# A change to a kernel

A Trainium2 kernel in Tile for eight cores. Each change is traced through the code before it is run; then its result is given, and at the end why.

## The inputs

From the reference program:

~~~python
D_MODEL = 1024
BATCH = 1
SEQ = 1024
DEPTH = 2
N_META = 16
CHUNK = 64
Q_BLOCK = 128
MIX_WIDTH = D_MODEL
LRU_WIDTH = MIX_WIDTH // 2
LRU_BLOCKS = 8
LRU_BLOCK_DIM = LRU_WIDTH // LRU_BLOCKS
LRU_CONV = 4
LRU_C = 8.0
ATT_WIDTH = MIX_WIDTH - LRU_WIDTH
DIFF_HEADS = 4
DIFF_HEAD_DIM = ATT_WIDTH // (2 * DIFF_HEADS)
V_HEAD_DIM = 2 * DIFF_HEAD_DIM
ROPE_THETA = 10000.0
D_FF = 3 * D_MODEL
FFN_CONV = 3
NORM_EPS = 1e-6
SUBLN_EPS = 1e-5
IN_WIDTH = 2 * LRU_WIDTH + 3 * ATT_WIDTH
NEG_INF = -1e30
kernel_name = "hymba_rglru_diffattn_convffn"
_drawn_inputs = setup_float32
def setup_float32(seed: int = 0) -> dict:
    key = jax.random.key(0)
    ks = jax.random.split(key, 26)
    f32 = jnp.float32
    L = DEPTH
    def nrm(k, shape, scale):
        return jax.random.normal(k, shape, f32) * scale
    def gain(k, shape):
        return 1.0 + 0.02 * jax.random.normal(k, shape, f32)
    u = jax.random.uniform(ks[13], (L, LRU_WIDTH), f32, 0.9, 0.999)
    s = u ** (1.0 / LRU_C)
    a_param = jnp.log(s) - jnp.log1p(-s)
    return {
        "x": nrm(ks[0], (BATCH, SEQ, D_MODEL), 1.0),
        "meta_tokens": nrm(ks[1], (N_META, D_MODEL), 1.0),
        "ln_mix_pre": gain(ks[2], (L, D_MODEL)),
        "ln_mix_post": gain(ks[3], (L, D_MODEL)),
        "ln_ffn_pre": gain(ks[4], (L, D_MODEL)),
        "ln_ffn_post": gain(ks[5], (L, D_MODEL)),
        "w_in": nrm(ks[6], (L, D_MODEL, IN_WIDTH), D_MODEL ** -0.5),
        "lru_conv_w": nrm(ks[7], (L, LRU_CONV, LRU_WIDTH), LRU_CONV ** -0.5),
        "lru_conv_b": nrm(ks[8], (L, LRU_WIDTH), 0.01),
        "lru_wa": nrm(ks[9], (L, LRU_BLOCKS, LRU_BLOCK_DIM, LRU_BLOCK_DIM), LRU_BLOCK_DIM ** -0.5),
        "lru_ba": nrm(ks[10], (L, LRU_BLOCKS, LRU_BLOCK_DIM), 0.01),
        "lru_wx": nrm(ks[11], (L, LRU_BLOCKS, LRU_BLOCK_DIM, LRU_BLOCK_DIM), LRU_BLOCK_DIM ** -0.5),
        "lru_bx": nrm(ks[12], (L, LRU_BLOCKS, LRU_BLOCK_DIM), 0.01),
        "lru_a_param": a_param,
        "lru_out_norm": gain(ks[14], (L, LRU_WIDTH)),
        "lam_q1": nrm(ks[15], (L, DIFF_HEAD_DIM), 0.1),
        "lam_k1": nrm(ks[16], (L, DIFF_HEAD_DIM), 0.1),
        "lam_q2": nrm(ks[17], (L, DIFF_HEAD_DIM), 0.1),
        "lam_k2": nrm(ks[18], (L, DIFF_HEAD_DIM), 0.1),
        "diff_subln": gain(ks[19], (L, V_HEAD_DIM)),
        "w_out": nrm(ks[20], (L, MIX_WIDTH, D_MODEL), MIX_WIDTH ** -0.5),
        "w_up": nrm(ks[21], (L, D_MODEL, 2 * D_FF), D_MODEL ** -0.5),
        "ffn_conv_w": nrm(ks[22], (L, FFN_CONV, D_FF), FFN_CONV ** -0.5),
        "ffn_conv_b": nrm(ks[23], (L, D_FF), 0.01),
        "w_down": nrm(ks[24], (L, D_FF, D_MODEL), D_FF ** -0.5),
    }
def setup_float32(seed=0):
    import zlib
    import numpy as np
    out = dict(_drawn_inputs(seed))
    spreads = {}
    factors = {'ln_ffn_post': 3.368,
     'lru_ba': 28.223,
     'lru_bx': 8.0,
     'lru_out_norm': 10.381,
     'lam_q2': 2.746,
     'diff_subln': 13.201,
     'ffn_conv_b': 6.987}
    for name, (base, spread) in spreads.items():
        noise = np.random.default_rng([zlib.crc32(name.encode()), seed]).standard_normal(out[name].shape)
        drawn = base * np.exp(spread * noise) if base else spread * noise
        out[name] = __import__('jax').numpy.asarray(drawn.astype(out[name].dtype))
    for name, factor in factors.items():
        out[name] = (out[name] * factor).astype(out[name].dtype)
    return out
def setup_inputs():
    return {k: jnp.asarray(v).astype(jnp.bfloat16) for k, v in setup_float32(0).items()}
~~~

## The kernel

This version passes the check below.

~~~python
import math
import ml_dtypes
import numpy as np
import concourse.bass as bass
from concourse import mybir
from concourse.expressions import smax
BF = mybir.dt.bfloat16
F32 = mybir.dt.float32
ACT = mybir.ActivationFunctionType
OP = mybir.AluOpType
AX = mybir.AxisListType
G = [list(range(8))]
D = 1024
NMETA = 16
TT = 1040
NS = (66, 64)
T0 = (0, 528)
TS = (528, 512)
NPB = ml_dtypes.bfloat16
def input_shard_spec():
    c8 = ("core_a", "core_b", "hbm")
    return {
        "lru_conv_w": (None, None, c8),
        "lru_conv_b": (None, c8),
        "lru_wa": (None, c8, None, None),
        "lru_ba": (None, c8, None),
        "lru_wx": (None, c8, None, None),
        "lru_bx": (None, c8, None),
        "lru_a_param": (None, c8),
        "ffn_conv_w": (None, None, c8),
        "ffn_conv_b": (None, c8),
    }
def _tables():
    ident = np.eye(128, dtype=np.float32)
    perm = np.zeros((128, 128), np.float32)
    for b in range(0, 128, 64):
        for i in range(32):
            perm[b + 32 + i, b + i] = 1.0
            perm[b + i, b + 32 + i] = 1.0
    inv = (1.0 / (10000.0 ** (np.arange(0, 64, 2, dtype=np.float32) / 64.0))).astype(np.float32)
    ang = np.arange(TT, dtype=np.float32)[None, :] * inv[:, None]
    c, s = np.cos(ang), np.sin(ang)
    cos = np.concatenate([c * 0.125, c * 0.125, c, c], 0)
    sin = np.concatenate([-s * 0.125, s * 0.125, -s, s], 0)
    qrow = np.zeros((9, TT), np.float32)
    krow = np.zeros((9, TT), np.float32)
    for i in range(8):
        b = NMETA + 128 * i
        qrow[i, b:b + 64] = 1.0
        krow[i, b + 64:b + 128] = -1e30
    krow[8, :] = 1.0
    sel = np.zeros((8, 82, 66), np.float32)
    for r in range(8):
        for f in range(66):
            if r == 0:
                sel[r, (66 + f) if f < 16 else f - 16, f] = 1.0
            else:
                sel[r, f, f] = 1.0
    t = lambda a: a.astype(NPB)
    return t(ident), t(perm), t(cos), t(sin), t(qrow), t(krow), t(sel)
def kernel(tc, ins, outs):
    nc = tc.nc
    V, S, PE, SP, PL = nc.vector, nc.scalar, nc.tensor, nc.sync, nc.gpsimd
    mult, add, sub, mx_ = OP.mult, OP.add, OP.subtract, OP.max
    ident_d, perm_d, cos_d, sin_d, qrow_d, krow_d, sel_d = [
        nc.inline_tensor(a, name=n) for a, n in zip(_tables(), ("t_id", "t_pm", "t_cos", "t_sin", "t_qr", "t_kr", "t_sel"))
    ]
    pid = SP.partition_id()
    pools = [
        tc.sbuf_pool(name="cst", bufs=1), tc.sbuf_pool(name="wts", bufs=1), tc.sbuf_pool(name="act", bufs=1),
        tc.psum_pool(name="big", bufs=2), tc.psum_pool(name="att", bufs=2), tc.psum_pool(name="acc", bufs=1),
    ]
    from contextlib import ExitStack
    with ExitStack() as st:
        cst, wts, sb, pbig, patt, pacc = [st.enter_context(p) for p in pools]
        def big(name="big"):
            return pbig.tile([128, 2, 512], F32, name="big", tag="big")
        def att(name="att"):
            return patt.tile([128, 512], F32, name="att", tag="att")
        ordered = mybir.DependencyInfo(mybir.DependencyClass.NoSync, mybir.DependencyReason.SCHED_ONLY)
        table = {"load": S.preload_act_table_set("natural_log_exp_and_others"), "base": [], "gelu": []}
        def base_act(out, in_, func, **kw):
            if table["gelu"]:
                ld = S.preload_act_table_set("natural_log_exp_and_others")
                for g in table["gelu"]:
                    tc.add_manual_dep(ld.ins, g.ins.name, ordered, reason="table order")
                table["load"], table["gelu"] = ld, []
            i = S.activation(out, in_, func, **kw)
            if table["load"] is not None:
                tc.add_manual_dep(i.ins, table["load"].ins.name, ordered, reason="table order")
            table["base"].append(i)
            return i
        def gelu_act(out, in_):
            i = S.activation(out, in_, ACT.Gelu_apprx_tanh)
            for b in table["base"]:
                tc.add_manual_dep(i.ins, b.ins.name, ordered, reason="table order")
            if not table["gelu"]:
                table["last"], table["base"] = table["base"], []
            else:
                for b in table["last"]:
                    tc.add_manual_dep(i.ins, b.ins.name, ordered, reason="table order")
            table["gelu"].append(i)
            return i
        xa = sb.tile([82, D], BF, name="xa", tag="xa")
        xb = sb.tile([64, D], BF, name="xb", tag="xb")
        sel = cst.tile([82, 66], BF, name="sel")
        ident = cst.tile([128, 128], BF, name="ident")
        SP.dma_start(out=xa[0:66, :], in_=ins["x"][0, bass.ds(smax(pid * 66 - 16, 0), 66), :])
        SP.dma_start(out=sel[:], in_=sel_d[bass.ds(pid, 1)].rearrange("o r f -> (o r) f"))
        S.dma_start(out=xa[66:82, :], in_=ins["meta_tokens"][:, :])
        S.dma_start(out=ident[:], in_=ident_d[:])
        SP.dma_start(out=xb[:], in_=ins["x"][0, bass.ds(pid * 64 + 512, 64), :])
        r128 = cst.tile([90, 128], BF, name="r128")
        r64 = cst.tile([40, 64], BF, name="r64")
        for i, n in enumerate(("ln_mix_pre", "ln_mix_post", "ln_ffn_pre", "ln_ffn_post")):
            S.dma_start(out=r128[16 * i:16 * i + 16], in_=ins[n].rearrange("l (k p) -> (l k) p", p=128))
        wi = [wts.tile([128, 8, 384], BF, name=f"wi{l}") for l in range(2)]
        wo = [wts.tile([128, 8, D], BF, name=f"wo{l}", tag="wo") for l in range(1)]
        wu = [wts.tile([128, 8, 768], BF, name=f"wu{l}", tag="wu") for l in range(1)]
        wd = [wts.tile([128, 24, D], BF, name=f"wd{l}", tag="wd") for l in range(1)]
        wo.append(wo[0]); wu.append(wu[0]); wd.append(wd[0])
        def load_wi(l, j):
            W = ins["w_in"][l].rearrange("(k p) c -> p k c", p=128)
            if j < 4:
                SPd = SP.dma_start(out=wi[l][:, :, j * 64:(j + 1) * 64], in_=W[:, :, bass.ds(pid * 64 + 512 * j, 64)])
            else:
                SPd = SP.dma_start(out=wi[l][:, :, 256:384], in_=W[:, :, bass.ds((pid // 2) * 128 + 2048, 128)])
            return SPd
        def load_wo(l, k):
            return SP.dma_start(out=wo[l][:, k], in_=ins["w_out"][l][k * 128:(k + 1) * 128, :])
        def load_wu(l, j):
            sec, kk = j // 4, j % 4
            W = ins["w_up"][l].rearrange("(k p) c -> p k c", p=128)
            return SP.dma_start(out=wu[l][:, 2 * kk:2 * kk + 2, sec * 384:(sec + 1) * 384],
                                in_=W[:, 2 * kk:2 * kk + 2, bass.ds(pid * 384 + 3072 * sec, 384)])
        def load_wd(l, k):
            return SP.dma_start(out=wd[l][:, k], in_=ins["w_down"][l][k * 128:(k + 1) * 128, :])
        for j in range(5):
            load_wi(0, j)
        pend = []
        for l in range(2):
            if l:
                pend += [(load_wi, l, j) for j in range(5)]
            pend += [(load_wo, l, k) for k in range(8)] + [(load_wu, l, j) for j in range(8)] + [(load_wd, l, k) for k in range(24)]
        def pump(n, on):
            for _ in range(n):
                if pend:
                    f, l, j = pend.pop(0)
                    d = f(l, j)
                    if on is not None:
                        tc.add_manual_dep(d.ins, on.ins.name, mybir.DependencyInfo(mybir.DependencyClass.Sync, mybir.DependencyReason.DATA), reason="pace")
        perm = cst.tile([128, 128], BF, name="perm")
        cos = cst.tile([128, TT], BF, name="cos")
        sin = cst.tile([128, TT], BF, name="sin")
        S.dma_start(out=perm[:], in_=perm_d[:])
        S.dma_start(out=cos[:], in_=cos_d[:])
        S.dma_start(out=sin[:], in_=sin_d[:])
        qT = cst.tile([128, TT], BF, name="qT")
        kT = cst.tile([128, TT], BF, name="kT")
        S.dma_start(out=qT[64:73], in_=qrow_d[:])
        S.dma_start(out=kT[64:73], in_=krow_d[:])
        SP.dma_start(out=r128[64:82], in_=ins["ffn_conv_w"].rearrange("l k (j p) -> (l k j) p", p=128))
        SP.dma_start(out=r128[82:88], in_=ins["ffn_conv_b"].rearrange("l (j p) -> (l j) p", p=128))
        SP.dma_start(out=r128[88:90], in_=ins["diff_subln"][:, :])
        SP.dma_start(out=r64[0:8, :], in_=ins["lru_conv_w"].rearrange("l k c -> (l k) c"))
        SP.dma_start(out=r64[8:10, :], in_=ins["lru_conv_b"][:, :])
        SP.dma_start(out=r64[10:12, :], in_=ins["lru_ba"].rearrange("l o c -> (l o) c"))
        SP.dma_start(out=r64[12:14, :], in_=ins["lru_bx"].rearrange("l o c -> (l o) c"))
        SP.dma_start(out=r64[14:16, :], in_=ins["lru_a_param"][:, :])
        for i, n in enumerate(("lam_q1", "lam_k1", "lam_q2", "lam_k2")):
            SP.dma_start(out=r64[16 + 2 * i:18 + 2 * i, :], in_=ins[n][:, :])
        SP.dma_start(out=r64[24:40, :], in_=ins["lru_out_norm"].rearrange("l (r c) -> (l r) c", c=64))
        wg = cst.tile([64, 2, 128], BF, name="wg")
        SP.dma_start(out=wg[:, :, 0:64], in_=ins["lru_wa"].rearrange("l o c d -> c (l o) d"))
        SP.dma_start(out=wg[:, :, 64:128], in_=ins["lru_wx"].rearrange("l o c d -> c (l o) d"))
        ones = cst.tile([128, 128], BF, name="ones")
        onesD = cst.tile([128, 128], BF, name="onesD")
        ones512 = cst.tile([128, 128], BF, name="ones512")
        ones128 = cst.tile([128, 128], BF, name="ones128")
        onesf = cst.tile([64, 128], F32, name="onesf")
        eps6 = cst.tile([128, 1], F32, name="eps6")
        eps5 = cst.tile([128, 1], F32, name="eps5")
        one_e = cst.tile([128, 1], F32, name="one_e")
        V.memset(onesD[:], 1.0 / 1024)
        V.memset(eps6[:], 1e-6)
        V.memset(ones[:], 1.0)
        V.memset(ones512[:], 1.0 / 512)
        V.memset(ones128[:], 1.0 / 128)
        V.memset(onesf[:], 1.0)
        V.memset(eps5[:], 1e-5)
        V.memset(one_e[:], 1.0 + 2.0 ** -23)
        vt = cst.tile([128, 9, 128], BF, name="vt")
        pTm = cst.tile([128, 512], BF, name="pTm")
        pTmm = cst.tile([128, 16], BF, name="pTmm")
        xr2 = cst.tile([128, TT + 8], BF, name="xr2")
        mixo = [cst.tile([128, 2, TS[s]], BF, name=f"mixo{s}") for s in range(2)]
        V.memset(vt[:, 0, :], 0.0)
        V.memset(pTm[:], 0.0)
        V.memset(pTmm[:], 0.0)
        V.memset(xr2[:, 0:4], 0.0)
        for s in range(2):
            V.memset(mixo[s][64:128, 1, :], 0.0)
        h = [cst.tile([128, 8, NS[s]], F32, name=f"h{s}") for s in range(2)]
        U = [cst.tile([128, 8, TS[s]], BF, name=f"U{s}") for s in range(2)]
        pc = cst.tile([128, 90], F32, name="pc")
        pc64 = cst.tile([128, 40], F32, name="pc64")
        tp = patt.tile([128, 90], BF, name="tp", tag="att")
        PE.transpose(tp[:, 0:90], r128[:], ident[0:90, 0:90])
        V.tensor_copy(pc[:], tp[:, 0:90])
        def gcol(kind, l):
            c = 16 * kind + 8 * l
            return pc[:, c:c + 8]
        def bc(ap, n):
            return ap.unsqueeze(2).broadcast_to((ap.shape[0], ap.shape[1], n))
        def params():
            tp2 = patt.tile([128, 40], BF, name="tp2", tag="att")
            PE.transpose(tp2[0:64, 0:40], r64[:], ident[0:40, 0:40])
            V.tensor_copy(pc64[0:64], tp2[0:64, 0:40])
            V.tensor_copy(pc64[64:128], tp2[0:64, 0:40])
            r = {}
            for l in range(2):
                for j in range(2):
                    t = cst.tile([128, 128], BF, name=f"cw{l}{j}")
                    for half in range(2):
                        tap = (3, 2, 1, 0)[2 * j + half]
                        for cc in range(2):
                            rows = slice(64 * half, 64 * half + 64)
                            V.tensor_scalar(out=t[rows, 64 * cc:64 * cc + 64], in0=ident[rows, 64 * half:64 * half + 64],
                                            scalar1=pc64[rows, 4 * l + tap:4 * l + tap + 1], scalar2=None, op0=mult)
                    r["cw", l, j] = t
            gb = cst.tile([128, 2], F32, name="gb")
            V.tensor_copy(gb[0:64, :], pc64[0:64, 10:12])
            V.tensor_copy(gb[64:128, :], pc64[64:128, 12:14])
            r["gb"] = gb
            ab = cst.tile([64, 2], F32, name="ab")
            V.scalar_tensor_tensor(out=ab[:], in0=pc64[0:64, 14:16], scalar=-1.0, in1=pc64[0:64, 14:16], op0=mult, op1=mx_)
            base_act(ab[:], ab[:], ACT.Exp, scale=-1.0)
            base_act(ab[:], ab[:], ACT.Ln, bias=1.0)
            am = cst.tile([64, 2], F32, name="am")
            V.tensor_scalar(out=am[:], in0=pc64[0:64, 14:16], scalar1=0.0, scalar2=None, op0=OP.min)
            V.tensor_tensor(out=am[:], in0=am[:], in1=ab[:], op=sub)
            ls8 = cst.tile([64, 2], F32, name="ls8")
            ls16 = cst.tile([64, 2], F32, name="ls16")
            V.tensor_scalar(out=ls8[:], in0=am[:], scalar1=8.0, scalar2=None, op0=mult)
            V.tensor_scalar(out=ls16[:], in0=am[:], scalar1=16.0, scalar2=None, op0=mult)
            r["ls8"], r["ls16"] = ls8, ls16
            pr = cst.tile([64, 4], F32, name="pr")
            V.tensor_tensor(out=pr[:, 0:2], in0=pc64[0:64, 16:18], in1=pc64[0:64, 18:20], op=mult)
            V.tensor_tensor(out=pr[:, 2:4], in0=pc64[0:64, 20:22], in1=pc64[0:64, 22:24], op=mult)
            lp = att()
            PE.matmul(lp[:, 0:4], onesf[:], pr[:], start=True, stop=True)
            le = cst.tile([128, 4], F32, name="le")
            base_act(le[:], lp[:, 0:4], ACT.Exp)
            nl = cst.tile([128, 2], F32, name="nl")
            V.tensor_tensor(out=nl[:], in0=le[:, 2:4], in1=le[:, 0:2], op=sub)
            sg = cst.tile([128, 2], F32, name="sg")
            for l in range(2):
                li = 0.8 - 0.6 * math.exp(-0.3 * l)
                V.tensor_scalar(out=nl[:, l:l + 1], in0=nl[:, l:l + 1], scalar1=-li, scalar2=None, op0=add)
                V.tensor_scalar(out=sg[:, l:l + 1], in0=pc[:, 88 + l:89 + l], scalar1=1.0 - li, scalar2=None, op0=mult)
            r["nl"], r["sg"] = nl, sg
            return r
        def gather(s, out, src, pat):
            with tc.collective(replica_groups=G, shared_outs=[out], sems=1, stream=f"s{s}") as cc:
                (recv,) = cc.sems
                inc = cc.remote_dma_broadcast_einops(out, src, remote_sem=recv, repeat=pat)
                cc.wait_inc(recv, inc, acquire=[out])
                return cc.last_trigger
        def alltoall(s, out, src, pat):
            with tc.collective(replica_groups=G, shared_outs=[out], sems=1, stream=f"s{s}") as cc:
                (recv,) = cc.sems
                inc = cc.remote_dma_broadcast_einops(out, src, remote_sem=recv, rearrange=pat)
                cc.wait_inc(recv, inc, acquire=[out])
                return cc.last_trigger
        def rstd_of(sq, n, s, epst=None):
            ps = att()
            for k in range(8):
                mm = PE.matmul(ps[:, :n], onesD[:], sq[:, k, :], start=(k == 0), stop=(k == 7))
            rs = sb.tile([128, n], F32, name="rs", tag=f"rs{s}")
            base_act(rs[:], ps[:, :n], ACT.Ln, bias=eps6[:])
            base_act(rs[:], rs[:], ACT.Exp, scale=-0.5)
            return rs
        def pre_norm(l, s, kind):
            n = NS[s]
            sq = sb.tile([128, 8, n], BF, name="sq", tag=f"sq{s}")
            S.activation(sq[:], h[s][:], ACT.Square)
            hg = sb.tile([128, 8, n], F32, name="hg", tag=f"hg{s}")
            V.tensor_tensor(out=hg[:], in0=h[s][:], in1=bc(gcol(kind, l), n), op=mult)
            rs = rstd_of(sq, n, s)
            u = sb.tile([128, 8, n], BF, name="u", tag=f"u{s}")
            V.tensor_tensor(out=u[:], in0=hg[:], in1=rs[:].unsqueeze(1).broadcast_to((128, 8, n)), op=mult)
            return gather(s, U[s][:].rearrange("p k (r f) -> p k r f", r=8), u[:], "R p k f -> S p k R f")
        def post_norm(l, s, kind, y):
            n = NS[s]
            yv = y[:, :, 0:4 * n].rearrange("p b (m f) -> p b m f", m=4)
            sq = sb.tile([128, 8, n], BF, name="sq", tag=f"sq{s}")
            S.activation(sq[:].rearrange("p (b m) f -> p b (m f)", b=2), y[:, :, 0:4 * n], ACT.Square)
            yg = sb.tile([128, 8, n], F32, name="hg", tag=f"hg{s}")
            for b in range(2):
                V.tensor_tensor(out=yg[:, 4 * b:4 * b + 4], in0=yv[:, b], in1=bc(gcol(kind, l)[:, 4 * b:4 * b + 4], n), op=mult)
            rs = rstd_of(sq, n, s)
            V.tensor_tensor(out=yg[:], in0=yg[:], in1=rs[:].unsqueeze(1).broadcast_to((128, 8, n)), op=mult)
            V.tensor_tensor(out=h[s][:], in0=h[s][:], in1=yg[:], op=add)
        def proj(l, s, m, ps):
            n4 = TS[s] // 2
            last = None
            for c in range(2):
                for k in range(8):
                    last = PE.matmul(ps[:, c, :n4], wi[l][:, k, 128 * m:128 * m + 128], U[s][:, k, c * n4:(c + 1) * n4],
                                     start=(k == 0), stop=(k == 7))
            return last
        def halves(t, s):
            return t.rearrange("p (c f) -> p c f", c=2)
        def stage_proj(l, s, P):
            T, t0 = TS[s], T0[s]
            n4 = T // 2
            ps = big()
            l0 = proj(l, s, 0, ps)
            S.activation(halves(xr2[0:64, 3 + t0:3 + t0 + T], s), ps[0:64, :, :n4], ACT.Copy)
            V.tensor_copy(halves(xr2[64:128, 4 + t0:4 + t0 + T], s), ps[0:64, :, :n4])
            gg = sb.tile([64, T], F32, name="gg", tag=f"gr{s}")
            gelu_act(halves(gg[:], s), ps[64:128, :, :n4])
            ps = big()
            l1 = proj(l, s, 1, ps)
            qk = sb.tile([128, T], BF, name="qk", tag="qk")
            S.activation(halves(qk[:], s), ps[:, :, :n4], ACT.Copy)
            ps = big()
            for c in range(2):
                PE.matmul(ps[:, c, :n4], perm[:], qk[:, c * n4:(c + 1) * n4], start=True, stop=True)
            t1 = sb.tile([128, T], BF, name="t1", tag="sql")
            t2 = sb.tile([128, T], BF, name="t2", tag="yk")
            V.tensor_tensor(out=t1[:], in0=qk[:], in1=cos[:, t0:t0 + T], op=mult)
            V.tensor_tensor(out=halves(t2[:], s), in0=ps[:, :, :n4], in1=halves(sin[:, t0:t0 + T], s), op=mult)
            V.tensor_tensor(out=qT[0:64, t0:t0 + T], in0=t1[0:64], in1=t2[0:64], op=add)
            V.tensor_tensor(out=kT[0:64, t0:t0 + T], in0=t1[64:128], in1=t2[64:128], op=add)
            off = NMETA if s == 0 else 0
            pv = att()
            for j in range(4):
                for k in range(8):
                    l2 = PE.matmul(pv[:, 128 * j:128 * j + 128], U[s][:, k, off + 128 * j:off + 128 * j + 128], wi[l][:, k, 256:384],
                                   start=(k == 0), stop=(k == 7))
            S.activation(vt[:, 1 + 4 * s:5 + 4 * s, :].rearrange("p j d -> p (j d)"), pv[:], ACT.Copy)
            if s == 0:
                pm = att()
                for k in range(8):
                    PE.matmul(pm[0:16, 0:128], U[s][:, k, 0:16], wi[l][:, k, 256:384], start=(k == 0), stop=(k == 7))
                S.activation(vt[0:16, 0, :], pm[0:16, 0:128], ACT.Copy)
            return gg, l0, l1, l2
        hprev = [None]
        def stage_lru(l, s, P, gr):
            T, t0 = TS[s], T0[s]
            n4 = T // 2
            pcv = big()
            for c in range(2):
                o = t0 + c * n4
                PE.matmul(pcv[:, c, :n4], P["cw", l, 0][:], xr2[:, 3 + o:3 + o + n4], start=True, stop=False)
                PE.matmul(pcv[:, c, :n4], P["cw", l, 1][:], xr2[:, 1 + o:1 + o + n4], start=False, stop=True)
            xc = sb.tile([128, T], BF, name="xc", tag=f"xc{s}")
            S.activation(halves(xc[:], s), pcv[:, :, :n4], ACT.Identity, bias=pc64[:, 8 + l:9 + l])
            pg = big()
            for c in range(2):
                PE.matmul(pg[:, c, :n4], wg[:, l, :], xc[0:64, c * n4:(c + 1) * n4], start=True, stop=True)
            z = sb.tile([128, T], F32, name="z", tag="z")
            V.tensor_scalar(out=halves(z[:], s), in0=pg[:, :, :n4], scalar1=P["gb"][:, l:l + 1], scalar2=-40.0, op0=add, op1=mx_)
            base_act(z[:], z[:], ACT.Exp, scale=-1.0)
            base_act(z[:], z[:], ACT.Ln, bias=1.0)
            base_act(z[:], z[:], ACT.Exp, scale=-1.0)
            a = sb.tile([64, T], F32, name="a", tag="lg")
            a2 = sb.tile([64, T], F32, name="a2", tag="a2")
            base_act(a2[:], z[0:64], ACT.Exp, scale=P["ls16"][:, l:l + 1])
            base_act(a[:], z[0:64], ACT.Exp, scale=P["ls8"][:, l:l + 1])
            base_act(a2[:], a2[:], ACT.Ln, scale=-1.0, bias=one_e[0:64])
            base_act(a2[:], a2[:], ACT.Exp, scale=0.5)
            ix = sb.tile([64, T], F32, name="ix", tag="ix")
            V.tensor_tensor(out=ix[:], in0=z[64:128], in1=xc[64:128], op=mult)
            V.tensor_tensor(out=ix[:], in0=ix[:], in1=a2[:], op=mult)
            hs = sb.tile([64, T], F32, name="hs", tag=f"hs{s}")
            V.tensor_tensor_scan(out=hs[:], data0=a[:], data1=ix[:], initial=(0.0 if s == 0 else hprev[0][:, TS[0] - 1:TS[0]]), op0=mult, op1=add)
            hprev[0] = hs
            V.tensor_tensor(out=mixo[s][0:64, 1, :], in0=hs[:], in1=gr[:], op=mult)
        def stage_att(l, s):
            t0 = T0[s]
            x0 = NMETA if s == 0 else t0
            i0 = 4 * s
            mxs = sb.tile([128, 5, 3], F32, name="mxs", tag="mxs")
            V.memset(mxs[:], -3e38)
            for j in range(4):
                i = i0 + j
                end = NMETA + 128 * (i + 1)
                cuts = [0] + [c for c in (400, 912) if c < end] + [end]
                for ci in range(len(cuts) - 1):
                    lo, hi = cuts[ci], cuts[ci + 1]
                    ps = att()
                    PE.matmul(ps[:, 0:hi - lo], qT[0:72, x0 + 128 * j:x0 + 128 * j + 128], kT[0:72, lo:hi], start=True, stop=True)
                    V.tensor_reduce(out=mxs[:, j, ci:ci + 1], in_=ps[:, 0:hi - lo], axis=AX.X, op=mx_)
            if s == 0:
                ps = att()
                PE.matmul(ps[:, 0:16], qT[0:72, 0:128], kT[0:72, 0:16], start=True, stop=True)
                V.tensor_reduce(out=mxs[:, 4, 0:1], in_=ps[:, 0:16], axis=AX.X, op=mx_)
            mc = sb.tile([128, 5], BF, name="mc", tag="mc")
            nq = 5 if s == 0 else 4
            V.tensor_reduce(out=mc[:, 0:nq], in_=mxs[:, 0:nq], axis=AX.X, op=mx_, negate=True)
            ps = att()
            for j in range(4):
                PE.matmul(ps[0:1, 128 * j:128 * j + 128], mc[:, j:j + 1], ident[:], start=True, stop=True)
            S.activation(qT[72 - 8 + 0:72 - 8 + 1, 0:1], qT[72 - 8 + 0:72 - 8 + 1, 0:1], ACT.Copy) if False else None
            mrow = sb.tile([1, 528], BF, name="mrow", tag="mrow")
            S.activation(mrow[:, 0:512], ps[0:1, 0:512], ACT.Copy)
            if s == 0:
                ps = att()
                PE.matmul(ps[0:1, 0:16], mc[:, 4:5], ident[:, 0:16], start=True, stop=True)
                S.activation(mrow[:, 512:528], ps[0:1, 0:16], ACT.Copy)
            o = pacc.tile([128, 512], F32, name="o", tag="o")
            den = pacc.tile([128, 512], F32, name="den", tag="den")
            tiles = list(range(0, i0 + 4))
            order = tiles + [-1]
            for idx, kt in enumerate(order):
                ks = 0 if kt < 0 else NMETA + 128 * kt
                c0 = 128 * (kt - i0) if kt > i0 else 0
                w = 512 - c0
                ps = att()
                PE.matmul(ps[:, 0:w], kT[0:72, ks:ks + 128], qT[0:72, x0 + c0:x0 + 512], start=True, stop=False)
                PE.matmul(ps[:, 0:w], ones[0:1, :], mrow[:, c0:512], start=False, stop=True)
                if kt < 0:
                    p = pTm
                    base_act(p[0:16, :], ps[0:16, 0:w], ACT.Exp)
                    vv = vt[:, 0, :]
                else:
                    p = sb.tile([128, 512], BF, name="pT", tag="pT", bufs=3)
                    base_act(p[:, c0:512], ps[:, 0:w], ACT.Exp)
                    vv = vt[:, 1 + kt, :]
                f, e = idx == 0, kt < 0
                PE.matmul(o[:, c0:512], vv, p[:, c0:512], start=f, stop=e, skip_group_check=True)
                PE.matmul(den[:, c0:512], ones[:], p[:, c0:512], start=f, stop=e, skip_group_check=True)
            rd = sb.tile([128, 528], F32, name="rd", tag="rd")
            base_act(rd[:, 0:512], den[:], ACT.Ln)
            if s == 0:
                ps = att()
                PE.matmul(ps[:, 0:16], kT[0:72, 0:128], qT[0:72, 0:16], start=True, stop=False)
                PE.matmul(ps[:, 0:16], ones[0:1, :], mrow[:, 512:528], start=False, stop=True)
                base_act(pTmm[0:16, :], ps[0:16, 0:16], ACT.Exp)
                om = att()
                PE.matmul(om[:, 0:16], vt[:, 0, :], pTmm[:], start=True, stop=True)
                PE.matmul(om[:, 16:32], ones[:], pTmm[:], start=True, stop=True)
                base_act(rd[:, 512:528], om[:, 16:32], ACT.Ln)
                base_act(rd[:], rd[:], ACT.Exp, scale=-1.0)
                V.tensor_tensor(out=mixo[s][:, 0, 0:16], in0=om[:, 0:16], in1=rd[:, 512:528], op=mult)
                V.tensor_tensor(out=mixo[s][:, 0, 16:528], in0=o[:], in1=rd[:, 0:512], op=mult)
            else:
                base_act(rd[:, 0:512], rd[:, 0:512], ACT.Exp, scale=-1.0)
                V.tensor_tensor(out=mixo[s][:, 0, :], in0=o[:], in1=rd[:, 0:512], op=mult)
        def exch_mix(l, s):
            n = NS[s]
            mr = sb.tile([128, 8, 2, n], BF, name="mr", tag=f"mr{s}")
            alltoall(s, mr[:], mixo[s][:].rearrange("p b (r f) -> p b r f", r=8), "R p b S f -> S p R b f")
            return mr
        def stage_out(l, s, P, mr):
            n = NS[s]
            od = sb.tile([128, 4, n], F32, name="od", tag="od")
            V.scalar_tensor_tensor(out=od[:], in0=mr[:, 1::2, 0, :], scalar=P["nl"][:, l:l + 1], in1=mr[:, 0::2, 0, :], op0=mult, op1=add)
            sql = sb.tile([128, 8, n], BF, name="sql", tag="sql")
            S.activation(sql[:], mr[:, :, 1, :], ACT.Square)
            sqo = sb.tile([128, 4, n], BF, name="sqo", tag="sqo")
            S.activation(sqo[:], od[:], ACT.Square)
            lg = sb.tile([64, 8, n], F32, name="lg", tag="lg")
            V.tensor_tensor(out=lg[:], in0=mr[0:64, :, 1, :], in1=bc(pc64[0:64, 24 + 8 * l:32 + 8 * l], n), op=mult)
            ps = att()
            for r in range(8):
                PE.matmul(ps[:, 0:n], ones512[:], sql[:, r, :], start=(r == 0), stop=(r == 7))
            PE.matmul(ps[:, n:5 * n], ones128[:], sqo[:].rearrange("p a f -> p (a f)"), start=True, stop=True)
            rs = sb.tile([128, 5 * n], F32, name="rsm", tag="rsm")
            base_act(rs[:, 0:n], ps[:, 0:n], ACT.Ln, bias=eps6[:])
            base_act(rs[:, n:5 * n], ps[:, n:5 * n], ACT.Ln, bias=eps5[:])
            base_act(rs[:], rs[:], ACT.Exp, scale=-0.5)
            yk = sb.tile([128, 8, n], BF, name="yk", tag="yk")
            for par in range(2):
                V.tensor_tensor(out=yk[64 * par:64 * par + 64, 0:4, :], in0=lg[:, par::2, :],
                                in1=rs[0:64, 0:n].unsqueeze(1).broadcast_to((64, 4, n)), op=mult)
            V.scalar_tensor_tensor(out=yk[:, 4:8, :].rearrange("p a f -> p (a f)"), in0=od[:].rearrange("p a f -> p (a f)"),
                                   scalar=P["sg"][:, l:l + 1], in1=rs[:, n:5 * n], op0=mult, op1=mult)
            y = big()
            for m in range(8):
                for kt in range(8):
                    mm = PE.matmul(y[:, m // 4, (m % 4) * n:(m % 4 + 1) * n], wo[l][:, kt, 128 * m:128 * m + 128], yk[:, kt, :],
                                   start=(kt == 0), stop=(kt == 7))
            post_norm(l, s, 1, y)
            return mm
        graw = [cst.tile([128, TT + 2], BF, name=f"graw{j}") for j in range(3)]
        for j in range(3):
            V.memset(graw[j][:, 0:2], 0.0)
        def stage_up(l, s):
            T, t0 = TS[s], T0[s]
            n4 = T // 2
            fo = sb.tile([128, 3, T], BF, name="fo", tag=f"fo{s}")
            ge = sb.tile([128, 3, T], BF, name="ge", tag="ge")
            marks = []
            c3s = []
            for j in range(3):
                ps = big()
                for c in range(2):
                    for k in range(8):
                        mm = PE.matmul(ps[:, c, :n4], wu[l][:, k, 128 * j:128 * j + 128], U[s][:, k, c * n4:(c + 1) * n4], start=(k == 0), stop=(k == 7))
                marks.append(mm)
                S.activation(halves(graw[j][:, 2 + t0:2 + t0 + T], s), ps[:, :, :n4], ACT.Copy)
                cw = lambda k: pc[:, 64 + 9 * l + 3 * k + j:65 + 9 * l + 3 * k + j]
                c1 = sb.tile([128, T], F32, name="c1", tag="z")
                V.tensor_scalar(out=c1[:], in0=graw[j][:, 2 + t0:2 + t0 + T], scalar1=cw(2), scalar2=pc[:, 82 + 3 * l + j:83 + 3 * l + j], op0=mult, op1=add)
                V.scalar_tensor_tensor(out=c1[:], in0=graw[j][:, 1 + t0:1 + t0 + T], scalar=cw(1), in1=c1[:], op0=mult, op1=add)
                c3 = sb.tile([128, T], BF, name="c3", tag="c3", bufs=3)
                V.scalar_tensor_tensor(out=c3[:], in0=graw[j][:, t0:t0 + T], scalar=cw(0), in1=c1[:], op0=mult, op1=add)
                c3s.append(c3)
            for j in range(3):
                gelu_act(ge[:, j, :], c3s[j][:])
            for j in range(3):
                ps = big()
                for c in range(2):
                    for k in range(8):
                        mm = PE.matmul(ps[:, c, :n4], wu[l][:, k, 384 + 128 * j:512 + 128 * j], U[s][:, k, c * n4:(c + 1) * n4], start=(k == 0), stop=(k == 7))
                marks.append(mm)
                V.tensor_tensor(out=halves(fo[:, j, :], s), in0=ps[:, :, :n4], in1=halves(ge[:, j, :], s), op=mult)
            return fo, marks
        def exch_ffn(l, s, fo):
            fr = sb.tile([128, 8, 3, NS[s]], BF, name="fr", tag=f"fr{s}")
            alltoall(s, fr[:], fo[:].rearrange("p j (r f) -> p j r f", r=8), "R p j S f -> S p R j f")
            return fr
        def stage_down(l, s, fr):
            n = NS[s]
            y = big()
            for m in range(8):
                for kt in range(24):
                    mm = PE.matmul(y[:, m // 4, (m % 4) * n:(m % 4 + 1) * n], wd[l][:, kt, 128 * m:128 * m + 128], fr[:, kt // 3, kt % 3, :],
                                   start=(kt == 0), stop=(kt == 23))
            post_norm(l, s, 3, y)
            return mm
        for s in range(2):
            n = NS[s]
            ps = big()
            for k in range(8):
                if s == 0:
                    PE.matmul(ps[:, k // 4, (k % 4) * n:(k % 4 + 1) * n], xa[:, 128 * k:128 * k + 128], sel[:], start=True, stop=True)
                else:
                    PE.matmul(ps[:, k // 4, (k % 4) * n:(k % 4 + 1) * n], xb[:, 128 * k:128 * k + 128], ident[0:64, 0:64], start=True, stop=True)
            V.tensor_copy(h[s][:].rearrange("p (b m) f -> p b (m f)", b=2), ps[:, :, 0:4 * n])
            tr = pre_norm(0, s, 0)
        P = params()
        pump(10, tr)
        def final(s):
            n = NS[s]
            hb = sb.tile([128, 8, n], BF, name="u", tag=f"u{s}")
            V.tensor_copy(hb[:], h[s][:])
            tps = patt.tile([128, 1024], BF, name="tpf", tag="att")
            for k in range(8):
                PE.transpose(tps[0:n, 128 * k:128 * k + 128], hb[:, k, :], ident[:])
            ho = sb.tile([66, D], BF, name="ho", tag="xa" if s == 0 else "xb")
            S.activation(ho[0:n, :], tps[0:n, :], ACT.Copy)
            fin = (wo[0][:] if s == 0 else wd[0][:, 0:8, :])
            gather(s, fin[0:n], ho[0:n], "R p f -> S p R f")
            if s == 0:
                SP.dma_start(out=outs[0][0, 0:50, :], in_=fin[16:66, 0, :])
                SP.dma_start(out=outs[0][0, 50:512, :].rearrange("(r i) d -> i r d", i=66), in_=fin[0:66, 1:8, :])
            else:
                SP.dma_start(out=outs[0][0, 512:1024, :].rearrange("(r i) d -> i r d", i=64), in_=fin[0:64])
        for l in range(2):
            grA, *mk = stage_proj(l, 0, P)
            for q in mk:
                pump(2, q)
            stage_lru(l, 0, P, grA)
            stage_att(l, 0)
            mrA = exch_mix(l, 0)
            grB, *mk = stage_proj(l, 1, P)
            for q in mk:
                pump(2, q)
            stage_lru(l, 1, P, grB)
            stage_att(l, 1)
            mrB = exch_mix(l, 1)
            q = stage_out(l, 0, P, mrA)
            pre_norm(l, 0, 2)
            pump(2, q)
            q = stage_out(l, 1, P, mrB)
            pre_norm(l, 1, 2)
            pump(2, q)
            foA, mk = stage_up(l, 0)
            for q in mk:
                pump(2, q)
            frA = exch_ffn(l, 0, foA)
            foB, mk = stage_up(l, 1)
            for q in mk:
                pump(2, q)
            frB = exch_ffn(l, 1, foB)
            q = stage_down(l, 0, frA)
            if l == 0:
                pre_norm(1, 0, 0)
            else:
                final(0)
            pump(1, q)
            q = stage_down(l, 1, frB)
            if l == 0:
                pre_norm(1, 1, 0)
                pump(15, q)
            else:
                final(1)
~~~

## The check

Each version is built for the chip and then run in the instruction-level simulator with its race detector on. The run must end, and the outputs must be finite and agree with the reference within bounds. A version can fail by a data race, a semaphore race, a deadlock, NaN or inf, wrong values, a read of memory that it has not written, or a refusal by the build. The simulator fills memory that was never written with NaN and refuses most reads of bytes that still belong to an earlier tile. Tile gives a tile its slot at its first write; tiles of one tag take their slots in the order in which the code first writes them, while other ready work may be reordered; a deadlock over slots is found when the kernel is built. The race detector takes semaphore waits and drains, with what follows from them, as order. Queue order serves between TensorE's matmuls and transposes, except in the row-tile case below; on another engine it does not order a compute instruction's write after an earlier compute instruction's read, whatever the distance. It also counts as data races, when nothing orders them, two engines on one PSUM bank and 32-partition quadrant, reads included; two matmuls from different row tiles of one tiling mode into one bank and quadrant; and two Pool instructions in which different Q7 cores both read or both write the same 16 partitions, the cores being counted from each operand's start partition. A wait on an engine's compute instruction covers its earlier compute instructions. Most reads of SBUF or PSUM bytes last written under another tensor's name are refused, padding included.

## Change 1, to the kernel above

~~~diff
--- before.py
+++ after.py
@@ -137,11 +137,9 @@
             return SP.dma_start(out=wd[l][:, k], in_=ins["w_down"][l][k * 128:(k + 1) * 128, :])
         for j in range(5):
             load_wi(0, j)
-        pend = []
-        for l in range(2):
-            if l:
-                pend += [(load_wi, l, j) for j in range(5)]
-            pend += [(load_wo, l, k) for k in range(8)] + [(load_wu, l, j) for j in range(8)] + [(load_wd, l, k) for k in range(24)]
+        def batch(f, l, n):
+            return [(f, l, k) for k in range(n)]
+        pend = batch(load_wo, 0, 8) + batch(load_wu, 0, 8) + batch(load_wd, 0, 24) + batch(load_wi, 1, 5)
         def pump(n, on):
             for _ in range(n):
                 if pend:
@@ -543,7 +541,7 @@
             V.tensor_copy(h[s][:].rearrange("p (b m) f -> p b (m f)", b=2), ps[:, :, 0:4 * n])
             tr = pre_norm(0, s, 0)
         P = params()
-        pump(10, tr)
+        pump(16, tr)
         def final(s):
             n = NS[s]
             hb = sb.tile([128, 8, n], BF, name="u", tag=f"u{s}")
@@ -563,39 +561,44 @@
         for l in range(2):
             grA, *mk = stage_proj(l, 0, P)
             for q in mk:
-                pump(2, q)
+                pump(3 if l else 2, q)
             stage_lru(l, 0, P, grA)
             stage_att(l, 0)
             mrA = exch_mix(l, 0)
+            if l == 1:
+                assert not pend
+                q = stage_down(0, 1, frB)
+                pre_norm(1, 1, 0)
+                pend += batch(load_wd, 1, 24)
+                pump(2, q)
             grB, *mk = stage_proj(l, 1, P)
             for q in mk:
                 pump(2, q)
             stage_lru(l, 1, P, grB)
-            stage_att(l, 1)
-            mrB = exch_mix(l, 1)
             q = stage_out(l, 0, P, mrA)
             pre_norm(l, 0, 2)
             pump(2, q)
+            stage_att(l, 1)
+            mrB = exch_mix(l, 1)
+            foA, mk = stage_up(l, 0)
+            for q in mk:
+                pump(3, q)
+            frA = exch_ffn(l, 0, foA)
             q = stage_out(l, 1, P, mrB)
             pre_norm(l, 1, 2)
-            pump(2, q)
-            foA, mk = stage_up(l, 0)
-            for q in mk:
-                pump(2, q)
-            frA = exch_ffn(l, 0, foA)
-            foB, mk = stage_up(l, 1)
-            for q in mk:
-                pump(2, q)
-            frB = exch_ffn(l, 1, foB)
+            assert all(f is load_wi for f, _, _ in pend), len(pend)
             q = stage_down(l, 0, frA)
             if l == 0:
                 pre_norm(1, 0, 0)
+                pend += batch(load_wo, 1, 8)
             else:
                 final(0)
-            pump(1, q)
-            q = stage_down(l, 1, frB)
+            foB, mk = stage_up(l, 1)
+            for q in mk:
+                pump(3, q)
             if l == 0:
-                pre_norm(1, 1, 0)
-                pump(15, q)
-            else:
-                final(1)
+                assert not pend
+                pend += batch(load_wu, 1, 8)
+            frB = exch_ffn(l, 1, foB)
+        stage_down(1, 1, frB)
+        final(1)
~~~

### Trace

1. The hunks, in order.
   - `pend` is rebuilt as wo0 (8), wu0 (8), wd0 (24), wi1 (5). The later layer-1 batches move to other points. Buffers: `wo`, `wu`, `wd` (one tile each, since `wo.append(wo[0])` and so on) and `wi[1]`.
   - `pump(10, tr)` becomes `pump(16, tr)`.
   - The main loop is reordered. `stage_out(l,0)` and `pre_norm(l,0,2)` precede `stage_att(l,1)`. `stage_up(l,0)` precedes `stage_out(l,1)`. `stage_down(l,0)` precedes `stage_up(l,1)`. The layer-0 `stage_down(0,1)` moves into layer 1, after `exch_mix(1,0)`. `stage_down(1,1)` and `final(1)` move after the loop. Tags touched: `z`, `lg`, `sql`, `yk`, `od`, `rsm`, `fr1`, `big`, `att`. Shared tiles: `U`, `xr2`, `kT`, `qT`, `vt`, `mixo`, `graw`, `h`. The streams are `s0` and `s1`.

2. Do the asserts hold, and is every weight loaded before use? The list starts with 8+8+24+5 = 45. `pump(16, tr)` takes wo0 and wu0, leaving 29. `stage_proj(0,0)` returns three marks: `pump(3 if l else 2, q)` takes 6, leaving 23. `stage_proj(0,1)` takes 6, leaving 17. The pump after `stage_out(0,0)` leaves 15, which is 10 wd and 5 wi. `stage_up(0,0)` returns six marks (three per `for j` loop), and `pump(3, q)` allows 18, so the list empties. The `all(...)` assert then runs on an empty list and holds. wo0 precedes `stage_out(0,0)`, wu0 precedes `stage_up(0,0)`, all 24 wd0 precede `stage_down(0,0)`, and wi1 precedes `stage_proj(1,0)`.

3. The same count further on. `pend += batch(load_wo, 1, 8)` gives 8. `stage_up(0,1)` allows 18, so `assert not pend` holds, and wu1 (8) is appended. `stage_proj(1,0)` allows 9, and the list empties. The l == 1 `assert not pend` holds. wd1 (24) is appended, then 2 go (22 left), 6 in `stage_proj(1,1)` (16), 2 after `stage_out(1,0)` (14), and 18 are allowed in `stage_up(1,0)`: empty. The assert holds again, and wd1 is complete before `stage_down(1,0)`.

4. Does a layer-1 load appear in the code before a layer-0 read of the same single tile? That would give wrong values with no error, since dependencies follow program order.
   - wo1 is appended after `stage_out(0,1)`, the last wo0 reader.
   - wu1 is appended after the second `stage_up(0,1)` loop, the last wu0 reader.
   - wd1 is appended after `q = stage_down(0, 1, frB)`, the last wd0 reader.
   
   Each batch therefore follows the final old read, and the write-after-read dependency is traced from there. DMA completion is awaited through semaphores that Tile emits.

5. Does `frB` in layer 1 name the right tile? In l = 1 the delayed `stage_down(0, 1, frB)` runs before `frB` is rebound at `exch_ffn(1,1)`. It reads layer 0's `fr1` tile. The next tile of tag `fr1` is first written by the second `exch_ffn(1,1)`, after that read. `frA` has its own tag, `fr0`.

6. Are `U[0]` and `U[1]` overwritten too early? For `U[0]` the sequence is proj(0,0) read, `pre_norm(0,0,2)` gather, up(0,0) read, `pre_norm(1,0,0)` gather, proj(1,0) read, `pre_norm(1,0,2)`, up(1,0). For `U[1]` it is proj(0,1), `pre_norm(0,1,2)`, up(0,1), then `pre_norm(1,1,0)` inside l = 1, proj(1,1), `pre_norm(1,1,2)`, up(1,1). Gathers and reads alternate in both. A peer that is late reading its own `U` is covered by `shared_outs=[out]` and the collective's ready signals; the internals of `tc.collective` are not printed. The residual `h[1]` gets its layer-0 FFN update in `stage_down(0,1)` just before `pre_norm(1,1,0)` reads it.

7. Shared sequence state. `stage_proj(1,0)` rewrites `xr2`, `kT`, `qT` and `vt` after `stage_att(0,1)` and `stage_lru(0,1)` have read the layer-0 contents. Layer-1 attention for s = 1 sees all of `vt` 0..8 from proj(1,0) and proj(1,1), both earlier. `hprev[0]` at `stage_lru(1,1)` is the `hs0` tile of `stage_lru(1,0)`; no stage between writes it. `graw` columns 528 and 529, which up(l,1) needs through `graw[j][:, t0:...]`, come from up(l,0)'s range 2..529 of the same layer. The next layer overwrites them only after up(0,1).

8. `mixo` and `mr`. `stage_lru(1,0)` rewrites `mixo[0]` long after the `exch_mix(0,0)` source read, which is traced. `mrA` is read by `stage_out(l,0)`, and nothing writes tag `mr0` in between. `mrB` lives across `stage_up(l,0)`, with its own tag `mr1`.

9. Can slots deadlock? A tag with `bufs=1` can deadlock where an older tile's last read comes later in code than the newer tile's first write. In `stage_up(l,0)`, `c1` shares `z` with `stage_lru(l,1)`, whose last use precedes. `stage_out(l,0)` uses `lg`, `sql`, `yk` after `stage_lru(l,1)` and `stage_proj(l,1)` finished with them. `ge` and `c3` (3 slots) end inside `stage_up`. `big` and `att` hold nothing across a stage boundary. Manual edges in `pump` point to earlier instructions. In code order every wait thus points backward, and the SP queue order can follow it.

10. Activation tables. The new order has gelus in up(0,0), base functions in out(0,1) and down(0,0), gelus in up(0,1), then the gelu of proj(1,0) with no base call between. That last case takes the `else` branch, adding edges to `table["last"]`, the base functions before this group. The following `base_act` in `stage_lru(1,0)` creates a load ordered after every gelu of the group. Here each group stays separated. `Copy`, `Square` and `Identity` are called without ordering, and the skill's ScalarE page puts cheap filler such as copy and identity in every set. Square is not named there as filler; it has a 1-ULP budget beside identity. The reorder changes only its position.

11. Does `final(0)` destroy live weights? `fin` is `wo[0]`, gathered into after `stage_out(1,1)`, which is now earlier in the same trip. `stage_up(1,1)` and `stage_down(1,1)` read only wu and wd. `final(1)` overwrites `wd[0][:, 0:8]` after `stage_down(1,1)`. All three SP output reads follow the gather's `acquire=[out]`.

12. Collective order. Stream `s0` now has two exchanges between some pairs on `s1` (mixA, then the gather of `U[0]`, before mixB). Every core runs the same code, so each stream's sequence matches on all cores; each call has its own `recv`. How semaphores are recycled within a stream is not printed.

13. Weighing. No fault was followed to a failure. The riskiest access is the wd1 load against the delayed layer-0 `stage_down(0, 1, frB)`. It is closed by `pend += batch(load_wd, 1, 24)` standing after that call, with `assert not pend` before it. The remaining doubt lies in the unprinted collective and scheduler behaviour under the new interleaving. The forecast is a pass.

Verdict before the run: it passes the check (chance of passing: 86 in 100).

### Result

The version passed the check.

## Why change 1 passed

A near version read memory that it had not written, or went out of bounds:

~~~text
concourse.bass_interp.WorkerFailure: Worker process crashed during simulation: 1 (exit code 1), 3 (exit code 1), 4 (exit code 1), 5 (exit code 1), 6 (exit code 1), 7 (exit code 1), 8 (exit code 1)
Worker 1 raised RuntimeError: Attempt to read data for sbuf tensor wd0_134 (id: 16) accessed memory that's uninitialized
(The other workers' errors are in this exception's `raised`, and on stderr.)
~~~

From that version to this one:

~~~diff
--- before.py
+++ after.py
@@ -138,9 +138,7 @@
         for j in range(5):
             load_wi(0, j)
-        pend = []
-        for l in range(2):
-            if l:
-                pend += [(load_wi, l, j) for j in range(5)]
-            pend += [(load_wo, l, k) for k in range(8)] + [(load_wu, l, j) for j in range(8)] + [(load_wd, l, k) for k in range(24)]
+        def batch(f, l, n):
+            return [(f, l, k) for k in range(n)]
+        pend = batch(load_wo, 0, 8) + batch(load_wu, 0, 8) + batch(load_wd, 0, 24) + batch(load_wi, 1, 5)
         def pump(n, on):
             for _ in range(n):
@@ -544,5 +542,5 @@
             tr = pre_norm(0, s, 0)
         P = params()
-        pump(10, tr)
+        pump(16, tr)
         def final(s):
             n = NS[s]
@@ -564,12 +562,14 @@
             grA, *mk = stage_proj(l, 0, P)
             for q in mk:
-                pump(2, q)
+                pump(3 if l else 2, q)
             stage_lru(l, 0, P, grA)
             stage_att(l, 0)
             mrA = exch_mix(l, 0)
             if l == 1:
+                assert not pend
                 q = stage_down(0, 1, frB)
                 pre_norm(1, 1, 0)
-                pump(15, q)
+                pend += batch(load_wd, 1, 24)
+                pump(2, q)
             grB, *mk = stage_proj(l, 1, P)
             for q in mk:
@@ -583,18 +583,21 @@
             foA, mk = stage_up(l, 0)
             for q in mk:
-                pump(2, q)
+                pump(3, q)
             frA = exch_ffn(l, 0, foA)
             q = stage_out(l, 1, P, mrB)
             pre_norm(l, 1, 2)
-            pump(2, q)
+            assert all(f is load_wi for f, _, _ in pend), len(pend)
             q = stage_down(l, 0, frA)
             if l == 0:
                 pre_norm(1, 0, 0)
+                pend += batch(load_wo, 1, 8)
             else:
                 final(0)
-            pump(1, q)
             foB, mk = stage_up(l, 1)
             for q in mk:
-                pump(2, q)
+                pump(3, q)
+            if l == 0:
+                assert not pend
+                pend += batch(load_wu, 1, 8)
             frB = exch_ffn(l, 1, foB)
         stage_down(1, 1, frB)
~~~

The weakest place is `stage_down(l, 0, frA)` in layer 0, which reads all 24 slices `wd[l][:, kt, ...]`. It now runs before `stage_up(l, 1)`, so fewer `pump` calls precede it. The rule is in the code and the message: every slice needs a `load_wd` earlier in program order, because Tile draws no dependency on a write not yet issued.

The list starts with wo (8), wu (8), wd (24), so 40 loads must be popped before that call. The near version popped 10 at the start, then 6, 6, 2, 12 (six marks at `pump(2, q)`) and 2: 38. Two slices, `wd[0][:, 22]` and `wd[0][:, 23]`, were unloaded, which fits `wd0_134` "accessed memory that's uninitialized". The message does not name the slice; likely slice 22.

This version pops 16, 6, 6, 2, then up to 18 at `pump(3, q)`, which covers the 15 left of 45. `pump(16, tr)` and `pump(3, q)` close it; the `assert all(f is load_wi ...` stops the build if a wo, wu or wd load is still pending.

In layer 1, wd1 is appended after `stage_down(0, 1, frB)`, and its 24 loads are popped as 2, 6, 2 and the rest before `stage_down(1, 0)`.

The trace in hindsight. The forecast was right. Steps 2 and 3 decided it: 45 entries, 29 after the first pump, 23, 17, 15, then empty; later 24, 22, 16, 14, then empty. Recounted, these agree with the code, and the near version's 38 against 40 shows that this was the real risk. Step 13 named the wd1 load against the delayed layer-0 read as riskiest; the run of the near version points to the wd0 loads instead, which step 2 had already closed. Steps 6 and 12 leaned on the unprinted inside of `tc.collective`, and step 10 on filler functions not all named. The pass settles these doubts for the simulator only; a chip was not run.

To carry over. When a consumer moves earlier in a kernel whose weight loads are popped from a list by paced calls, recount the pops before that consumer against the list up to its last slice, and count again wherever later batches reuse the same tile.
